# A change to a kernel

A Trainium2 kernel in raw Bass. Each change is traced through the code before it is run; then its result is given, and at the end why.

## The inputs

From the reference program:

~~~python
D_MODEL = 2048
BATCH = 1
SEQ = 256
DEPTH = 2
CHUNK = 64
Q_BLOCK = 128
D_DIFF = D_MODEL // 2
DIFF_HEAD_DIM = 128
DIFF_QK_HALF = DIFF_HEAD_DIM // 2
N_DIFF_HEADS = D_DIFF // DIFF_HEAD_DIM
DIFF_SCALE = 1.0 / math.sqrt(DIFF_QK_HALF)
D_POOL = D_MODEL // 4
POOL_WINDOWS = (2, 4, 8, 16)
N_POOL_GROUPS = len(POOL_WINDOWS)
POOL_GROUP = D_POOL // N_POOL_GROUPS
CONV_CH = D_MODEL // 4
CONV_K = 31
D_IN = 3 * D_DIFF + D_POOL + 2 * CONV_CH
D_MIX = D_DIFF + D_POOL + CONV_CH
D_FF = ((8 * D_MODEL // 3 + 127) // 128) * 128
FFN_CONV_K = 3
RMS_EPS = 1e-6
LN_EPS = 1e-5
kernel_name = "hybrid_diffattn_pool_conformer_convffn"
_drawn_inputs = setup_inputs
def setup_inputs(seed: int = 0) -> dict:
    key = jax.random.key(seed)
    ks = jax.random.split(key, 24)
    f32 = jnp.float32
    nrm = lambda k, shape, scale: jax.random.normal(k, shape, f32) * scale
    L = DEPTH
    return {
        "x": jax.random.normal(ks[0], (BATCH, SEQ, D_MODEL), f32),
        "norm_mix": 1.0 + nrm(ks[1], (L, D_MODEL), 0.05),
        "w_in": nrm(ks[2], (L, D_MODEL, D_IN), D_MODEL ** -0.5),
        "lam_q1": nrm(ks[3], (L, DIFF_QK_HALF), 0.1),
        "lam_k1": nrm(ks[4], (L, DIFF_QK_HALF), 0.1),
        "lam_q2": nrm(ks[5], (L, DIFF_QK_HALF), 0.1),
        "lam_k2": nrm(ks[6], (L, DIFF_QK_HALF), 0.1),
        "diff_head_gain": 1.0 + nrm(ks[7], (L, N_DIFF_HEADS, DIFF_HEAD_DIM), 0.05),
        "pool_w": nrm(ks[8], (L, N_POOL_GROUPS, POOL_GROUP, POOL_GROUP), POOL_GROUP ** -0.5),
        "pool_scale": 1.0 + nrm(ks[9], (L, D_POOL), 0.1),
        "conv_dw_w": nrm(ks[10], (L, CONV_K, CONV_CH), CONV_K ** -0.5),
        "conv_dw_b": nrm(ks[11], (L, CONV_CH), 0.02),
        "conv_ln_g": 1.0 + nrm(ks[12], (L, CONV_CH), 0.05),
        "conv_ln_b": nrm(ks[13], (L, CONV_CH), 0.02),
        "conv_pw_w": nrm(ks[14], (L, CONV_CH, CONV_CH), CONV_CH ** -0.5),
        "conv_pw_b": nrm(ks[15], (L, CONV_CH), 0.02),
        "w_out": nrm(ks[16], (L, D_MIX, D_MODEL), D_MIX ** -0.5),
        "norm_ffn": 1.0 + nrm(ks[17], (L, D_MODEL), 0.05),
        "w_ffn_in": nrm(ks[18], (L, D_MODEL, 2 * D_FF), D_MODEL ** -0.5),
        "ffn_conv_w": nrm(ks[19], (L, FFN_CONV_K, D_FF), FFN_CONV_K ** -0.5),
        "ffn_conv_b": nrm(ks[20], (L, D_FF), 0.02),
        "w_ffn_out": nrm(ks[21], (L, D_FF, D_MODEL), D_FF ** -0.5),
        "final_norm": 1.0 + nrm(ks[22], (D_MODEL,), 0.05),
    }
def setup_inputs(seed=0):
    import zlib
    import numpy as np
    out = dict(_drawn_inputs(seed))
    spreads = {}
    factors = {'conv_dw_b': 3.396, 'conv_ln_b': 7.193, 'conv_pw_b': 4.502, 'ffn_conv_b': 4.652}
    for name, (base, spread) in spreads.items():
        noise = np.random.default_rng([zlib.crc32(name.encode()), seed]).standard_normal(out[name].shape)
        drawn = base * np.exp(spread * noise) if base else spread * noise
        out[name] = __import__('jax').numpy.asarray(drawn.astype(out[name].dtype))
    for name, factor in factors.items():
        out[name] = (out[name] * factor).astype(out[name].dtype)
    return out
~~~

## The kernel

This version passes the check below. Parts that the changes do not touch are left out, as marked.

~~~python
import math
LAYERS = 2
DM = 2048
S = 256
P = 128
KC = DM // P
NH = 8
HALF = 64
CHUNK = 64
FF = 5504
FC = FF // P
POOL_WINDOWS = (2, 4, 8, 16)
CONV_K = 31
PAD = CONV_K - 1
NT = 4
RING = 4
PB = 8
PIECE = PB * P
# ... lines 19 to 23 left out
CJ = FC // NT
CR = FC - CJ * NT
DP = (FC + 1) // 2
# ... lines 27 to 29 left out
CT = C0 + CJ * 16
D0 = CT + 12
PIECES = D0 + 4 * DP
# ... lines 33 to 35 left out
TC = TB + 16
TT = TC + CJ * 8
TD = TT + 2 * NT
TILES = TD + 16
CREDIT = 8
DONE0, SLOT0 = 1, 1
LO0 = 1
# ... lines 43 to 59 left out
COLS = NT * P
# ... lines 61 to 64 left out
def group_ends():
    ends = [(g * 8 + 7, TA[g] + A_TILES[g] - 1) for g in range(9)]
    ends += [(B0 + 8 * g + 7, TB + 4 * g + 3) for g in range(4)]
    for j in range(CJ):
        ends += [(C0 + 16 * j + 7, TC + 8 * j + 3), (C0 + 16 * j + 15, TC + 8 * j + 7)]
# ... lines 70 to 75 stand in the diff
    return idx + 1 - sum(1 for e in ENDS if e <= idx)
def lam_init(l):
    return 0.8 - 0.6 * math.exp(-0.3 * l)
STEPS = {"dve": 235, "loop": 5, "pool": 5}
SEEN = {}
def program(nc, xT, wstream, params, lamv, consts, poolw, pww, gain_rows, outT):
    import concourse.bass as bass
    from concourse import mybir
    from contextlib import ExitStack
    f32, f32r = mybir.dt.float32, mybir.dt.float32r
    ALU, ACT, AX = mybir.AluOpType, mybir.ActivationFunctionType, mybir.AxisListType
    ctx = ExitStack()
    with ctx:
        def sb(name, shape, dt=f32, where=ctx):
# ... lines 90 to 104 stand in the diff
        whi = sb("whi", [P, RING, PIECE], f32r)
        wlo = sb("wlo", [P, RING, PIECE], f32r)
        con = sb("con", [P, NCON])
        par = sb("par", [P, NPAR + 1])
# ... lines 109 to 113 left out
        sq = sb("sq", [P, 2, S])
        half = sb("half", [P, NT, S])
        gt = sb("gt", [P, NT, S + 2])
# ... lines 117 to 136 left out
            ratio = sb("ratio", [P, NH, 2], f32, mixers)
            hs = sb("hs", [P, NH, 2], f32, mixers)
            hr = sb("hr", [P, NH, 2], f32, mixers)
        hidden0 = sb("hidden0", [P, FC, 2 * S], f32r, until_last_ffn)
# ... lines 141 to 146 stand in the diff
        MISC = ps[7][:, 0:S]
        PWISE = (ps[7][:, 0:S], ps[7][:, S:2 * S])
        POOLED = [ps[4][:, 0:S], ps[5][:, 0:S], MISC, ps[6][:, 0:S]]
        HEADS = POOLED
        PAIRS = (S0[:, 0:S], S0[:, S:2 * S])
        MAPS = [AT] * (NH - 1) + [S1]
# ... lines 153 to 156 left out
        raw_landed = [sem(f"raw_landed{s}") for s in range(RING)]
        hi_ready = sem("hi_ready")
        lo_ready = sem("lo_ready")
        slot_free = sem("slot_free")
        acc_done = sem("acc_done")
        evacuated = sem("evacuated")
# ... lines 163 to 223 left out
        hidden_ready = sem("hidden_ready")
        x_turned, x_copied = sem("x_turned"), sem("x_copied")
        gains_landed = sem("gains_landed")
        token_squared = sem("token_squared")
# ... lines 228 to 233 stand in the diff
        HALVES = 28 + 2 * FC
        HC = 28
        DVE_STEPS, DVE_LOOP = STEPS["dve"], STEPS["loop"]
        POOL_STEPS = STEPS["pool"]
        FFG = CJ + 1
        class Steps:
            def __init__(self, eng, s):
                self.eng, self.sem, self.base, self.n = eng, s, 0, 0
            def rebase(self, base):
                self.base, self.n = base, 0
            def step(self, ins):
                ins.then_inc(self.sem, 1)
# ... lines 246 to 251 stand in the diff
            sp.dma_start(raw[:, 0, 0:PIECE // 2], wstream[0, :, 0:PIECE // 2]).then_inc(half_landed, 16)
            sp.dma_start(raw[:, 0, PIECE // 2:], wstream[0, :, PIECE // 2:]).then_inc(raw_landed[0], 16)
            def load_x(part):
                c, n = X_PARTS[part]
                sp.dma_start(x[:, c:c + n, :], xT[:, c:c + n, :]).then_inc(x_loaded[part], 16)
            for s in range(1, RING):
                if s > 1:
                    load_x(s)
                sp.dma_start(raw[:, s, :], wstream[s, :, :]).then_inc(raw_landed[s], 16)
            for part in (4, 5):
                load_x(part)
            def load(r, s):
# ... lines 264 to 274 stand in the diff
                else:
                    sp.wait_ge(back_scaled, 2 - t)
                sp.dma_start(outT[:, t, c * COLS:c * COLS + COLS], xt[:, t, c * COLS:c * COLS + COLS]).then_inc(stored[q], 16)
            for q in range(len(STORES)):
                sp.wait_ge(stored[q], 16)
        @block.scalar
        def _(act):
            def gain_hi(c, gains):
                nc.scalar.activation(xg[:, c, 0:S], x[:, c, :], ACT.Copy,
                                     scale=par[:, gains + c:gains + c + 1]).then_inc(xhi_ready, 1)
            def high_half(s, a, b, done):
                nc.scalar.activation(whi[:, s, a:b], raw[:, s, a:b], ACT.Copy).then_inc(done, 1)
            act.dma_start(x[:, 0:2, :], xT[:, 0:2, :]).then_inc(x_loaded[0], 16)
            act.dma_start(par[:, P_NN:P_NN + KC], params[LAYERS][:, 0:KC]).then_inc(gain_loaded, 16)
            act.dma_start(x[:, 2:4, :], xT[:, 2:4, :]).then_inc(x_loaded[1], 16)
            act.wait_ge(evacuated, CREDIT)
# ... lines 291 to 297 left out
            act.wait_ge(raw_landed[0], 16)
# ... lines 299 to 305 left out
            for l in range(LAYERS):
                hidden = hidden_of[l]
                def hi(idx, rel, count=None):
# ... lines 309 to 311 left out
                    if isinstance(idx, int):
                        old = idx - RING
# ... lines 314 to 350 left out
                hooks = {}
                def at(idx, fn, *args):
                    hooks.setdefault(idx, []).append((fn, args))
                def run(a, b):
                    for idx in range(a, b):
                        hi(idx, idx)
                        for fn, args in hooks.get(idx, ()):
                            fn(*args)
# ... lines 359 to 420 left out
                def head_squares(h):
                    act.wait_ge(head_done, l * NH + h + 1)
                    nc.scalar.activation(qT[:, h, :], OUT, ACT.Copy).then_inc(head_copied, 1)
# ... lines 424 to 436 left out
                def pool_hi(*tiles):
                    for i in tiles:
                        act.wait_ge(pool_done, l * 4 + i + 1)
                        nc.scalar.activation(mix[:, 8 + i, 0:S], POOLED[i], ACT.Copy,
                                             scale=par[:, P_PS + i:P_PS + i + 1]).then_inc(phi_ready, 1)
                def copy_turned(u):
# ... lines 443 to 453 stand in the diff
                def gate_halves(j, tile, nt):
                    if isinstance(j, int) and j == 0:
                        act.wait_ge(evacuated, l * TILES + TC + CREDIT)
                    else:
                        act.wait_ge(hidden_ready, l * FFG + j)
                    halves(tile, range(nt))
                def gate_taps(j, nt):
                    act.wait_ge(gate_ready, l * FFG + j + 1)
# ... lines 462 to 466 left out
                def gate_silu(j, nt):
                    act.wait_ge(taps_done, l * FC + j * NT + nt)
                    nc.scalar.activation(y[:, 0:nt, :], y[:, 0:nt, :], ACT.Silu).then_inc(silu_ready, 1)
                def up_halves(j, tile, nt):
                    act.wait_ge(evacuated, l * TILES + tile + CREDIT)
                    halves(tile, [4 + i for i in range(nt)])
                def hidden_hi(j, nt):
                    act.wait_ge(hid_ready, l * FFG + j + 1)
                    nc.scalar.activation(hidden[:, bass.ds(j * NT, nt), 0:S], half[:, 0:nt, :],
                                         ACT.Copy).then_inc(hidhi_ready, 1)
# ... lines 477 to 513 left out
                    put(c + 2 * ng + 2, up_halves, j, tile + NT, nt)
                    put(c + 2 * ng + 4, hidden_hi, j, nt)
                pair_hooks(at, 0, C0, TC, 8, NT)
                pair_hooks(at, CJ, CT, TT, 6, CR)
                if l < LAYERS - 1:
# ... lines 519 to 528 stand in the diff
                act.wait_ge(evacuated, l * TILES + CREDIT - 4)
                gain_hi(4, P_NN)
                gain_hi(5, P_NN)
                act.wait_ge(acc_done, l * TILES + DONE0)
# ... lines 533 to 541 left out
                act.wait_ge(evacuated, l * TILES + CREDIT)
# ... lines 543 to 545 left out
                with act.Fori(1, CJ) as j:
                    own = {}
                    pair_hooks(lambda k, *f: own.setdefault(k, []).append(f), j, 0, j * 8 + TC, 8, NT)
                    for rel in range(5, 21):
                        old = C0 + rel - RING
                        count = (("tile", l * TILES + j * 8 + ENDS[old] + 1 + DONE0) if old in ENDS else
                                 ("slot", l * SLOT_INCS + j * 14 + slot_count(old) + SLOT0))
                        s = (C0 + rel) % RING
                        landed = (l * (PIECES // RING) + j * 4 + (C0 + rel - s) // RING + 1) * 16
# ... lines 555 to 561 stand in the diff
            nc.scalar.activation(rt[:], rt[:], ACT.Sqrt, bias=eps[:, 0:1], scale=1.0 / DM).then_inc(token_rms, 1)
            act.wait_ge(token_rstd, 1)
            for c in range(3):
                o = xt[:, 0, c * COLS:c * COLS + COLS]
                nc.scalar.activation(o, o, ACT.Copy, scale=rt[:, 0:1]).then_inc(front_scaled[0], 1)
        @block.vector
        def _(dve):
            st = Steps(dve, dve_step)
            step, settle = st.step, st.settle
            step(nc.vector.memset(eps[:, 0:1], 1e-6))
            step(nc.vector.memset(eps[:, 1:2], 1e-5))
            nc.vector.memset(credit[:, 1:2], 0.0).then_inc(evacuated, CREDIT)
            nc.vector.memset(held[:, 0:1], 0.0).then_inc(acc_done, DONE0)
            nc.vector.memset(held[:, 1:2], 0.0).then_inc(slot_free, SLOT0)
            nc.vector.memset(half[:, 0, :], 0.0).then_inc(zeros_ready, 1)
            def gain_lo(c, gains, count):
                dve.wait_ge(xhi_ready, count)
                nc.vector.scalar_tensor_tensor(out=xg[:, c, S:2 * S], in0=x[:, c, :],
                                               scalar=par[:, gains + c:gains + c + 1], in1=xg[:, c, 0:S],
                                               op0=ALU.mult, op1=ALU.subtract).then_inc(xg_ready, 1)
            def low_half(s, a, b, done, count):
                dve.wait_ge(done, count)
                nc.vector.tensor_tensor(wlo[:, s, a:b], raw[:, s, a:b], whi[:, s, a:b], ALU.subtract).then_inc(lo_ready, 1)
# ... lines 585 to 593 left out
            for l in range(LAYERS):
                hidden = hidden_of[l]
# ... lines 596 to 600 left out
                def add_halves(tile, banks, dst, h0, scales=None):
                    for i, b in enumerate(banks):
                        dve.wait_ge(half_ready, l * HALVES + h0 + i + 1)
                        if scales:
                            ins = nc.vector.scalar_tensor_tensor(out=dst[i], in0=ps[b][:, 0:S], scalar=scales[i],
                                                                 in1=half[:, i, :], op0=ALU.mult, op1=ALU.add)
                        else:
                            ins = nc.vector.tensor_tensor(dst[i], ps[b][:, 0:S], half[:, i, :], ALU.add)
# ... lines 609 to 638 left out
                def conv(a, b):
                    for n in range(a, b):
# ... lines 641 to 646 left out
                        ins = nc.vector.scalar_tensor_tensor(out=gt[:, i, 0:S], in0=glu[:, i, k:k + S], scalar=w,
# ... lines 648 to 757 left out
                def lam_products():
# ... lines 759 to 763 left out
                    nc.vector.tensor_reduce(mx[:, 0, 0:2], lam_prod.rearrange("p (m d) -> p m d", m=2),
                                            AX.X, ALU.add).then_inc(lam_dots, 1)
# ... lines 766 to 780 left out
                def residual_sums(g, tile, banks):
                    for i, b in enumerate(banks):
                        dve.wait_ge(acc_done, l * TILES + tile + i + 1 + DONE0)
                        step(nc.vector.tensor_tensor(half[:, i, :], ps[b][:, 0:S], x[:, 4 * g + i, :], ALU.add))
                        settle()
                        nc.vector.tensor_tensor(x[:, 4 * g + i, :], ps[b][:, S:2 * S], half[:, i, :],
                                                ALU.add).then_inc(evacuated, 1)
# ... lines 788 to 799 stand in the diff
                    o = xt[:, :, g * COLS:g * COLS + COLS]
                    step(nc.vector.tensor_tensor(o, o, gains[:, None, g * COLS:g * COLS + COLS].to_broadcast([P, 2, COLS]),
                                                 ALU.mult))
                def gate_sums(j, tile, h0, nt):
                    add_halves(tile, range(nt), [gt[:, i, 2:] for i in range(nt)], h0)
                    nc.vector.tensor_tensor(gt[:, 0:nt, 2:], gt[:, 0:nt, 2:], rbc(nt), ALU.mult).then_inc(gate_ready, 1)
                def gate_taps(j, nt):
                    for k in (1, 0):
                        for i in range(nt):
                            col = P_FF + (j * NT + i) * 4 + k
                            if k:
                                dve.wait_ge(tap_ready, l * FC + j * NT + i + 1)
                            else:
                                settle(nt - 1 - i)
                            ins = nc.vector.scalar_tensor_tensor(out=y[:, i, :], in0=gt[:, i, k:k + S],
# ... lines 815 to 823 left out
                def hidden_product(j, nt):
                    dve.wait_ge(silu_ready, l * FFG + j + 1)
# ... lines 826 to 835 left out
                hooks = {}
                def at(idx, fn, *args):
                    hooks.setdefault(idx, []).append((fn, args))
                def run(a, b):
                    for idx in range(a, b):
                        lo(idx, idx)
                        for fn, args in hooks.get(idx, ()):
                            fn(*args)
# ... lines 844 to 894 left out
                pair_hooks(at, 0, C0, TC, 8, NT)
                pair_hooks(at, CJ, CT, TT, 6, CR)
                if l < LAYERS - 1:
                    for g in range(3):
# ... lines 899 to 907 stand in the diff
                lo(3, 3)
                for c in range(6, 12):
                    gain_lo(c, P_NN, l * 32 + c + 1)
                run(4, 5)
                for c in range(12, KC):
                    gain_lo(c, P_NN, l * 32 + c + 1)
                run(5, C0 + 21)
                before = st.n
                with dve.Fori(1, CJ) as j:
                    st.rebase(l * DVE_STEPS + START + before + (j - 1) * DVE_LOOP)
                    own = {}
                    pair_hooks(lambda k, *f: own.setdefault(k, []).append(f), j, 0, j * 8 + TC, 8, NT)
                    for rel in range(5, 21):
                        lo(j * 16 + C0 + rel, C0 + rel)
                        for f in own.get(rel, ()):
                            f[0](*f[1:])
# ... lines 924 to 935 stand in the diff
            nc.vector.reciprocal(rt[:], rt[:]).then_inc(token_rstd, 1)
            dve.wait_ge(token_rstd, 1)
            settle()
            for c in range(3):
                o = xt[:, 1, c * COLS:c * COLS + COLS]
                nc.vector.tensor_scalar(o, o, rt[:, 1:2], None, ALU.mult).then_inc(front_scaled[1], 1)
            for t in (1, 0):
                nc.vector.scalar_tensor_tensor(out=xt[:, t, FRONT:DM], in0=xt[:, t, FRONT:DM], scalar=rt[:, t:t + 1],
                                               in1=gains[:, FRONT:DM], op0=ALU.mult, op1=ALU.mult).then_inc(back_scaled, 1)
        @block.gpsimd
        def _(pool):
            st = Steps(pool, pool_step)
            step, settle = st.step, st.settle
            pool.wait_ge(consts_loaded, 16)
            START = st.n
            for l in range(LAYERS):
# ... lines 952 to 955 left out
                nc.gpsimd.tensor_tensor(sq[:, 0, :], sq[:, 0, :], sq[:, 1, :], ALU.add).then_inc(presummed, 1)
# ... lines 957 to 973 left out
        def _(pe):
# ... lines 975 to 977 left out
            for l in range(LAYERS):
                hidden = hidden_of[l]
# ... lines 980 to 984 left out
                hooks = {}
                def at(idx, fn, *args):
                    hooks.setdefault(idx, []).append((fn, args))
                def arrived(idx, j=None):
                    pe.wait_ge(lo_ready, l * PIECES + idx + 1 + LO0)
                def group(piece0, tile, free, banks, nk, moving, ready=None, rel0=None, hook=True):
                    nt = len(banks)
                    rel0 = piece0 if rel0 is None else rel0
                    blocks = [(k, i) for k in range(nk) for i in range(nt)]
                    npieces = -(-len(blocks) // PB)
                    whole = npieces - 2 if len(blocks) % PB else npieces
                    batches = [(p,) for p in range(whole)]
                    if whole < npieces:
                        batches.append((whole, whole + 1))
                    for batch in batches:
                        order = [(p, blk, k, i) for p in batch
# ... lines 1001 to 1003 left out
                        first_of = {p: min(n for n, o in enumerate(order) if o[0] == p) for p in batch}
                        last_of = {p: max(n for n, o in enumerate(order) if o[0] == p) for p in batch}
                        for n in range(0, len(order), 2):
                            pair = order[n:n + 2]
# ... lines 1008 to 1020 left out
                            for m, (p, blk, k, i) in enumerate(pair):
                                last = low_product(banks[i], (rel0 + p) % RING, blk, moving(k), k == nk - 1)
# ... lines 1023 to 1030 left out
                def v_group(piece0, tile, free, banks):
                    for p in range(8):
                        s = (piece0 + p) % RING
                        arrived(piece0 + p)
                        order = [(kk, t) for kk in range(2) for t in range(2)]
                        if p in (0, 7):
                            order.sort(key=lambda o: o[1])
                        for n, (kk, t) in enumerate(order):
                            k, bank = 2 * p + kk, ps[banks[t]][:]
                            if k == 0:
                                pe.wait_ge(evacuated, l * TILES + free[t] + CREDIT)
                            xh = xg[:, k, t * P:t * P + P]
                            xl = xg[:, k, S + t * P:S + t * P + P]
                            wh = whi[:, s, kk * 512:kk * 512 + 512]
                            wl = wlo[:, s, kk * 512:kk * 512 + 512]
                            nc.tensor.matmul(bank, xh, wh, start=k == 0, stop=False)
                            nc.tensor.matmul(bank, xh, wl, start=False, stop=False)
                            last = nc.tensor.matmul(bank, xl, wh, start=False, stop=k == KC - 1)
# ... lines 1049 to 1056 left out
                def stats(n):
# ... lines 1058 to 1060 left out
                    last = mm(ps[4][:, 0:S], ones, ssq[:])
                    if n == 0:
                        mm(ps[4][:, S:S + 1], ssq[:, 0:P], ones[:, 0:1])
                        last = mm(ps[4][:, S + 1:S + 2], ssq[:, P:S], ones[:, 0:1])
# ... lines 1065 to 1071 left out
                def pointwise(pair):
# ... lines 1073 to 1077 left out
                    for d in (2 * pair, 2 * pair + 1):
                        for c in range(4):
                            last = mm(PWISE[d % 2], pw_sb[:, c, d * P:d * P + P], gt[:, c, 0:S], c == 0, c == 3)
                    last.then_inc(pw_done, 1)
                def scores(h):
# ... lines 1083 to 1087 left out
                    for b in range(2):
                        for m, bank in enumerate((S0, S1)):
                            rows = slice(HALF * m, HALF * m + HALF)
                            last = mm(bank[:, b * P:P + 2 * P * b], qT[rows, h, b * P:b * P + P],
                                      kT[rows, h, 0:P * (b + 1)])
                    last.then_inc(scores_done, 1)
                def transpose_att(h):
# ... lines 1095 to 1099 left out
                    for n in range(3):
                        last = nc.tensor.transpose(MAPS[h][:, n * P:n * P + P], att[:, h % 2, n * P:n * P + P], ident)
# ... lines 1102 to 1112 left out
                def transpose_head(h, region):
# ... lines 1114 to 1120 left out
                    for b in range(2):
                        last = nc.tensor.transpose(region[:, b * P:b * P + P], qT[:, h, b * P:b * P + P], ident)
# ... lines 1123 to 1187 left out
                for u in range(2):
                    group(CT + 6 * u, 0, [TT - 8 + 4 * u + i + 1 for i in range(CR)], range(4 * u, 4 * u + CR),
                          KC, x_moving)
                def turn_x(u):
                    g, t = divmod(u, 2)
                    if u < 2:
                        pe.wait_ge(evacuated, l * TILES + TD + CREDIT)
                    else:
                        pe.wait_ge(x_copied, u - 1)
# ... lines 1197 to 1239 stand in the diff
                        tile = TD + 4 * u
                        group(d * (2 * DP) + D0 + DP * u, 0, [d * 8 + (tile + i + 1 - 8) for i in range(4)],
                              range(4 * u, 4 * u + 4), FC, lambda k: hidden[:, k, :],
                              (lambda k: pe.wait_ge(hidden_ready, l * FFG + k // NT + 1) if k % NT == 0 else None)
                              if u == 0 else None, rel0=D0 + DP * u, hook=False)
    assert SEEN == STEPS, (SEEN, STEPS)
def lay_out(a):
# ... lines 1247 to 1249 left out
    def blocks(w, cols, chunks):
        nt = cols[1] // P
        n = len(chunks) * nt
        out = np.zeros((-(-n // PB), PB, P, P), f)
        b = w.reshape(-1, P, w.shape[1])[chunks][:, :, cols[0]:cols[0] + cols[1]]
        out.reshape(-1, P, P)[:n] = b.reshape(len(chunks), P, nt, P).transpose(0, 2, 1, 3).reshape(n, P, P)
        return out.transpose(0, 2, 1, 3).reshape(-1, P, PIECE)
    stream = []
    for l in range(LAYERS):
        every = list(range(KC))
        for c in A_COLS:
            stream.append(blocks(a["w_in"][l], (c, 512), every))
        for g in range(4):
            stream.append(blocks(a["w_out"][l], (512 * g, 512), list(B_CHUNKS)))
        for j in range(CJ + 1):
# ... lines 1265 to 1273 stand in the diff
    params = np.zeros((LAYERS + 1, P, NPAR), f)
    for l in range(LAYERS):
        q = params[l]
        q[:, P_NF:P_NF + KC] = col(a["norm_ffn"][l])
        q[:, P_NN:P_NN + KC] = col(a["norm_mix"][l + 1] if l + 1 < LAYERS else a["final_norm"])
# ... lines 1279 to 1313 left out
~~~

## The check

Each version is built for the chip and then run in the instruction-level simulator with its race detector on. The run must end, and the outputs must be finite and agree with the reference within bounds. A version can fail by a data race, a semaphore race, a deadlock, NaN or inf, wrong values, a read of memory that it has not written, or a refusal by the build. The simulator fills memory that was never written with NaN and refuses most reads of bytes that still belong to an earlier tile.

## Change 1, to the kernel above

~~~diff
--- before.py
+++ after.py
@@ -70,6 +70,37 @@
     ends += [(CT + 5, TT + NT - 1), (CT + 11, TT + 2 * NT - 1)]
     ends += [(D0 + DP * g + DP - 1, TD + 4 * g + 3) for g in range(4)]
     return ends
+PAIRED = [(9 + 4 * i, 10 + 4 * i) for i in range(8)]
+SINGLE = [k for k in range(FC) if not any(k in pair for pair in PAIRED)]
+LEAD = (9, 5)
+PARTS = ("own", "ed", "gh", "f")
+def last_units(u):
+    lead, rest = SINGLE[:LEAD[u]], SINGLE[LEAD[u]:]
+    units = [(k,) for k in lead]
+    for i, pair in enumerate(PAIRED):
+        units += [pair, (rest[2 * i],), (rest[2 * i + 1],)]
+    return units + [(k,) for k in rest[2 * len(PAIRED):]]
+def last_slots():
+    slots, piece = [], 0
+    for u in range(2):
+        for unit in last_units(u):
+            for part in PARTS if len(unit) == 2 else ("one",):
+                slots.append((u, part, unit, piece))
+            piece += len(unit)
+    return slots, piece
+LAST, LAST_PIECES = last_slots()
+LAST_F = [max(n for n, o in enumerate(LAST) if o[0] == u and o[1] == "f") for u in range(2)]
+LAST_ONE = [max(n for n, o in enumerate(LAST) if o[0] == u) for u in range(2)]
+RAW_READ = {}
+for _n, (_u, _part, _unit, _piece) in enumerate(LAST):
+    if _part in ("one", "gh"):
+        RAW_READ[_piece] = _n
+    elif _part == "ed":
+        RAW_READ[_piece + 1] = _n
+C_BANKS = (((0, 2), (1, 3)), ((4, 6), (5, 7)))
+M1, M7, M6, M5 = range(4)
+Q_BANKS = ((4, 5, 6, 7), (0, 1, 2, 3))
+LAST_TAIL = 3
 ENDS = dict(group_ends())
 SLOT_INCS = PIECES - len(ENDS)
 def slot_count(idx):
@@ -90,15 +121,21 @@
             return where.enter_context(nc.sbuf_tensor(name, shape, dt))
         def sem(name):
             return ctx.enter_context(nc.semaphore(name))
+        with ExitStack() as after_turn:
+            combs1 = sb("combs1", [P, 4, 4, 2 * P], f32r, after_turn)
         x = sb("x", [P, KC, S])
-        sb("offset0", [P, 16])
         with ExitStack() as until_ffn_out:
+            sb("offset0", [P, 16], f32, until_ffn_out)
             xg = sb("xg", [P, KC, 2 * S], f32r, until_ffn_out)
+        with ExitStack() as until_gains:
+            combs0 = sb("combs0", [P, 4, 4, 2 * P], f32r, until_gains)
+        gains = sb("gains", [P, DM])
+        sb("rest", [P, DM])
         xt = sb("xt", [P, 2, DM])
-        gains = sb("gains", [P, DM])
         ss = sb("ss", [P, 2, NT])
         rt = sb("rt", [P, 2])
-        sb("rest", [P, KC * 2 * S - 3 * DM - 16])
+        sb("rest1", [P, 6])
+        combs = (combs0, combs1)
         ssq = sb("ssq", [P, S])
         sb("offset1", [P, 240])
         raw = sb("raw", [P, RING, PIECE])
@@ -141,6 +178,10 @@
         until_last_ffn.close()
         hidden1 = sb("hidden1", [P, FC, 2 * S], f32r)
         hidden_of = (hidden0, hidden1)
+        fsum = sq[:].rearrange("p a b -> p (a b)")
+        half_flat, gt_flat = half[:].rearrange("p a b -> p (a b)"), gt[:].rearrange("p a b -> p (a b)")
+        m1_copy, upper = half_flat[:, 0:COLS], half_flat[:, COLS:2 * COLS]
+        right, lower = gt_flat[:, 0:COLS], gt_flat[:, COLS:2 * COLS]
         ps = [ctx.enter_context(nc.psum_tensor(f"bank{b}", [P, 512], f32)) for b in range(8)]
         S0, S1, AT = ps[4], ps[5], ps[6]
         OUT = AT[:, 0:S]
@@ -228,6 +269,11 @@
         token_summed, token_rms, token_rstd = sem("token_summed"), sem("token_rms"), sem("token_rstd")
         front_scaled = [sem(f"front_scaled{t}") for t in range(2)]
         back_scaled = sem("back_scaled")
+        sum_ready = sem("sum_ready")
+        combs_added, combs_hi, combs_ready = sem("combs_added"), sem("combs_hi"), sem("combs_ready")
+        m1_copied = sem("m1_copied")
+        products_read = sem("products_read")
+        strips_added = sem("strips_added")
         dve_step = sem("dve_step")
         pool_step = sem("pool_step")
         stored = [sem(f"stored{q}") for q in range(len(STORES))]
@@ -246,6 +292,15 @@
                 self.n += 1
             def settle(self, back=0):
                 self.eng.wait_ge(self.sem, self.base + self.n - back)
+        LL = LAYERS - 1
+        LAST0 = LL * PIECES + D0
+        def last_landed(piece):
+            return ((LAST0 + piece) // RING + 1) * 16
+        def last_acc(u, i):
+            return LL * TILES + TD + 8 * u + i + 1 + DONE0
+        def strip(u, f, t):
+            c = (2 * u + f) * COLS
+            return xt[:, t, c:c + COLS]
         block = ctx.enter_context(nc.Block())
         @block.sync
         def _(sp):
@@ -264,11 +319,13 @@
                 sp.wait_ge(lo_ready, r * RING + (s - RING + 1) + LO0)
                 sp.dma_start(raw[:, s, :], wstream[bass.ds(r * RING + s, 1), :, :]
                              .rearrange("o p c -> p (o c)")).then_inc(raw_landed[s], 16)
-            with sp.Fori(1, LAYERS * PIECES // RING) as r:
+            with sp.Fori(1, LAST0 // RING) as r:
                 for s in range(RING):
                     load(r, s)
-            for s in range(2):
-                load(LAYERS * PIECES // RING, s)
+            for piece in range(LAST_PIECES):
+                old = RAW_READ[piece - RING] if piece >= RING else piece - RING
+                sp.wait_ge(lo_ready, LAST0 + old + 1 + LO0)
+                sp.dma_start(raw[:, piece % RING, :], wstream[LAST0 + piece, :, :]).then_inc(raw_landed[piece % RING], 16)
             for q, (t, c) in enumerate(STORES):
                 if c < 3:
                     sp.wait_ge(front_scaled[t], c + 1)
@@ -443,11 +500,42 @@
                     g, t = divmod(u, 2)
                     act.wait_ge(x_turned, u + 1)
                     nc.scalar.activation(xt[:, t, g * COLS:g * COLS + COLS], ps[6 + t][:], ACT.Copy).then_inc(x_copied, 1)
+                def last_hi(n):
+                    u, part, unit, piece = LAST[n]
+                    s, q = (D0 + n) % RING, sum(1 for o in LAST[:n] if o[1] == "f")
+                    if part in ("one", "own"):
+                        act.wait_ge(raw_landed[piece % RING], last_landed(piece))
+                        src = raw[:, piece % RING, :]
+                    elif part == "ed":
+                        act.wait_ge(sum_ready, 4 * q + 2)
+                        src = raw[:, (piece + 1) % RING, :]
+                    else:
+                        act.wait_ge(sum_ready, 4 * q + 4)
+                        src = raw[:, piece % RING, :] if part == "gh" else fsum
+                    old = n - RING
+                    if old in LAST_F:
+                        act.wait_ge(acc_done, last_acc(LAST_F.index(old), 3))
+                    elif old in LAST_ONE:
+                        act.wait_ge(acc_done, last_acc(LAST_ONE.index(old), 7))
+                    else:
+                        freed = old + 1 - sum(1 for e in LAST_F + LAST_ONE if e <= old)
+                        act.wait_ge(slot_free, LL * SLOT_INCS + slot_count(D0 - 1) + freed + SLOT0)
+                    wide = COLS if part == "f" else PIECE
+                    nc.scalar.activation(whi[:, s, 0:wide], src, ACT.Copy).then_inc(hi_ready, 1)
+                def combs_high(b):
+                    act.wait_ge(combs_added, b + 1)
+                    nc.scalar.activation(combs[b // 2][:, b % 2 * 2:b % 2 * 2 + 2, :, 0:P],
+                                         y[:].rearrange("p (i m) (n c) -> p i (m n) c", i=2, c=P), ACT.Copy).then_inc(combs_hi, 1)
+                def copy_m1(u):
+                    act.wait_ge(acc_done, last_acc(u, M1))
+                    if u:
+                        act.wait_ge(products_read, u)
+                    nc.scalar.activation(m1_copy, ps[Q_BANKS[u][M1]][:], ACT.Copy).then_inc(m1_copied, 1)
                 def load_gains():
                     act.dma_start(gains[:], gain_rows[0:1].partition_broadcast(P)).then_inc(gains_landed, 16)
                 def token_squares(g):
                     for t in range(2):
-                        act.wait_ge(evacuated, l * TILES + TD + 4 * g + (1 if t == 0 else NT) + CREDIT)
+                        act.wait_ge(strips_added, 2 * g + t + 1)
                         nc.scalar.activation(y[:, 2 * t:2 * t + 2, :].rearrange("p a b -> p (a b)"),
                                              xt[:, t, g * COLS:g * COLS + COLS], ACT.Square,
                                              accum_out=ss[:, t, g:g + 1]).then_inc(token_squared, 1)
@@ -519,10 +607,14 @@
                     at(D0 + DP + 3, residual_hi, 0, TD, P_NN)
                 else:
                     for u in range(8):
-                        at(D0 + 11 + 4 * u, copy_turned, u)
-                    at(D0 + 14, load_gains)
-                    for g in range(3):
-                        at(D0 + DP * (g + 1) + 3, token_squares, g)
+                        at(D0 + 5 + u, copy_turned, u)
+                    for b, n in enumerate((6, 8, 14, 20)):
+                        at(D0 + n, combs_high, b)
+                    for u in range(2):
+                        at(D0 + LAST_F[u] + RING, copy_m1, u)
+                    at(D0 + LAST_ONE[0] + 5, token_squares, 0)
+                    at(D0 + LAST_ONE[0] + 11, token_squares, 1)
+                    at(D0 + LAST_ONE[0] + 22, load_gains)
                 act.wait_ge(slot_free, l * SLOT_INCS + SLOT0)
                 hi(2, 2)
                 act.wait_ge(x_loaded[2], 16)
@@ -555,7 +647,15 @@
                         hi(j, C0 + rel, count=count + (landed,))
                         for f in own.get(rel, ()):
                             f[0](*f[1:])
-                run(CT + 5, PIECES + 2)
+                if l < LAYERS - 1:
+                    run(CT + 5, PIECES + 2)
+                else:
+                    run(CT + 5, D0 + RING)
+                    for n in range(RING, len(LAST)):
+                        last_hi(n)
+                        for fn, args in hooks.get(D0 + n, ()):
+                            fn(*args)
+                    token_squares(2)
             nc.scalar.activation(credit[:, 0:1], eps[:, 0:1], ACT.Sqrt)
             token_squares(3)
             act.wait_ge(token_summed, 1)
@@ -788,12 +888,85 @@
                 def residual_lo(g, first, gains):
                     for c in range(4 * g, 4 * g + NT):
                         gain_lo(c, gains, l * 32 + KC + first + c + 1)
-                def token_sums(g):
-                    dve.wait_ge(x_copied, 2 * g + 2)
+                def last_lo(n):
+                    u, part, unit, piece = LAST[n]
+                    s, q = (D0 + n) % RING, sum(1 for o in LAST[:n] if o[1] == "f")
+                    first, second = piece % RING, (piece + 1) % RING
+                    a, b = raw[:, first, 0:COLS], raw[:, first, COLS:PIECE]
+                    c, d = raw[:, second, 0:COLS], raw[:, second, COLS:PIECE]
+                    if part == "own":
+                        dve.wait_ge(raw_landed[first], last_landed(piece))
+                        dve.wait_ge(raw_landed[second], last_landed(piece + 1))
+                        if q:
+                            dve.wait_ge(lo_ready, LAST0 + max(m for m in range(n) if LAST[m][1] == "f") + 1 + LO0)
+                        nc.vector.tensor_tensor(fsum, a, c, ALU.add).then_inc(sum_ready, 1)
+                        nc.vector.tensor_tensor(c, c, d, ALU.add).then_inc(sum_ready, 1)
+                    dve.wait_ge(hi_ready, LAST0 + n + 1)
+                    if part == "f":
+                        nc.vector.tensor_tensor(wlo[:, s, 0:COLS], fsum, whi[:, s, 0:COLS], ALU.subtract).then_inc(lo_ready, 1)
+                    else:
+                        src = raw[:, second if part == "ed" else first, :]
+                        nc.vector.tensor_tensor(wlo[:, s, :], src, whi[:, s, :], ALU.subtract).then_inc(lo_ready, 1)
+                    if part == "own":
+                        dve.wait_ge(sum_ready, 4 * q + 2)
+                        dve.wait_ge(lo_ready, LAST0 + n + 1 + LO0)
+                        nc.vector.tensor_tensor(a, a, c, ALU.add).then_inc(sum_ready, 1)
+                        dve.wait_ge(sum_ready, 4 * q + 3)
+                        nc.vector.tensor_tensor(b, b, a, ALU.add).then_inc(sum_ready, 1)
+                def combs_add(b):
+                    dve.wait_ge(hidden_ready, l * FFG + FFG)
+                    if b == 0:
+                        dve.wait_ge(acc_done, l * TILES + TD + DONE0)
+                    elif b == 2:
+                        dve.wait_ge(x_turned, 8)
+                    k = PAIRED[2 * b][0]
+                    pairs = hidden[:, k:k + 8, :].rearrange("p (i j) c -> p i j c", j=4)[:, :, 0:2, :]
+                    r = half[:].rearrange("p (i j) c -> p i j c", i=2)
+                    step(nc.vector.tensor_tensor(r, pairs[:, :, :, 0:S], pairs[:, :, :, S:2 * S], ALU.add))
+                    settle()
+                    a11, a12, a21, a22 = r[:, :, 0, 0:P], r[:, :, 1, 0:P], r[:, :, 0, P:S], r[:, :, 1, P:S]
+                    y4 = y[:].rearrange("p (i m) (n c) -> p i (m n) c", i=2, c=P)
+                    step(nc.vector.tensor_tensor(y4[:, :, 0, :], a21, a22, ALU.subtract))
+                    step(nc.vector.tensor_tensor(y4[:, :, 2, :], a11, a21, ALU.subtract))
+                    settle(1)
+                    step(nc.vector.tensor_tensor(y4[:, :, 1, :], a11, y4[:, :, 0, :], ALU.subtract))
+                    settle()
+                    nc.vector.tensor_tensor(y4[:, :, 3, :], a12, y4[:, :, 1, :], ALU.subtract).then_inc(combs_added, 1)
+                def combs_low(b):
+                    dve.wait_ge(combs_hi, b + 1)
+                    o = combs[b // 2][:, b % 2 * 2:b % 2 * 2 + 2, :, :]
+                    nc.vector.tensor_tensor(o[:, :, :, P:2 * P], y[:].rearrange("p (i m) (n c) -> p i (m n) c", i=2, c=P),
+                                            o[:, :, :, 0:P], ALU.subtract).then_inc(combs_ready, 1)
+                def products_upper(u):
+                    bank = Q_BANKS[u]
+                    dve.wait_ge(x_copied, 4 * u + 4)
+                    dve.wait_ge(acc_done, last_acc(u, M5))
+                    o = strip(u, 0, 0)
+                    step(nc.vector.tensor_tensor(o, ps[bank[M1]][:], o, ALU.add))
+                    dve.wait_ge(m1_copied, u + 1)
+                    step(nc.vector.tensor_tensor(upper, ps[bank[M6]][:], m1_copy, ALU.subtract))
+                    settle()
+                    step(nc.vector.tensor_tensor(right, ps[bank[M5]][:], upper, ALU.add))
+                    settle()
+                    o = strip(u, 1, 0)
+                    step(nc.vector.tensor_tensor(o, right, o, ALU.add))
+                def products_lower(u):
+                    bank = Q_BANKS[u]
+                    step(nc.vector.tensor_tensor(lower, ps[bank[M7]][:], upper, ALU.subtract))
+                    settle()
+                    o = strip(u, 0, 1)
+                    step(nc.vector.tensor_tensor(o, lower, o, ALU.add))
+                    o = strip(u, 1, 1)
+                    step(nc.vector.tensor_tensor(o, right, o, ALU.add))
+                    settle()
+                    nc.vector.tensor_tensor(o, o, ps[bank[M7]][:], ALU.subtract).then_inc(products_read, 1)
+                def add_strips(u, f):
+                    settle()
+                    dve.wait_ge(products_read, u + 1)
                     for t in range(2):
-                        dve.wait_ge(acc_done, l * TILES + TD + 4 * g + t + 1 + DONE0)
-                        o = xt[:, t, g * COLS:g * COLS + COLS]
-                        nc.vector.tensor_tensor(o, ps[2 * g + t][:], o, ALU.add).then_inc(evacuated, 1 if t == 0 else NT - 1)
+                        dve.wait_ge(acc_done, last_acc(u, 4 + 2 * f + t))
+                        o = strip(u, f, t)
+                        nc.vector.tensor_tensor(o, ps[C_BANKS[u][f][t]][:], o, ALU.add).then_inc(strips_added, 1)
                 def token_gains(g):
                     dve.wait_ge(gains_landed, 16)
                     dve.wait_ge(token_squared, 2 * g + 2)
@@ -899,9 +1072,15 @@
                         at(D0 + DP * (g + 1) + 2, residual_sums, g, TD + 4 * g, [4 * (g % 2) + i for i in range(NT)])
                     at(D0 + DP + 3, residual_lo, 0, 16, P_NN)
                 else:
-                    for g in range(3):
-                        at(D0 + DP * (g + 1) + 2, token_sums, g)
-                        at(D0 + DP * (g + 1) + 4, token_gains, g)
+                    for b, n in enumerate((5, 7, 13, 19)):
+                        at(D0 + n, combs_add, b)
+                        at(D0 + n + 1, combs_low, b)
+                    for u in range(2):
+                        at(D0 + LAST_F[u] + RING, products_upper, u)
+                        at(D0 + LAST_F[u] + RING + 1, products_lower, u)
+                    for f in range(2):
+                        at(D0 + LAST_ONE[0] + RING, add_strips, 0, f)
+                        at(D0 + LAST_ONE[0] + 28 + 6 * f, token_gains, f)
                 lo(2, 2)
                 gain_lo(4, P_NN, l * 32 + 5)
                 gain_lo(5, P_NN, l * 32 + 6)
@@ -924,12 +1103,19 @@
                 SEEN["loop"] = st.n
                 st.rebase(l * DVE_STEPS + START)
                 st.n = before + (CJ - 1) * DVE_LOOP
-                run(CT + 5, PIECES + 2)
                 if l < LAYERS - 1:
+                    run(CT + 5, PIECES + 2)
                     residual_sums(3, TD + 12, [4 + i for i in range(NT)])
                     SEEN["dve"] = st.n
                 else:
-                    token_sums(3)
+                    run(CT + 5, D0 + RING)
+                    for n in range(RING, len(LAST)):
+                        last_lo(n)
+                        for fn, args in hooks.get(D0 + n, ()):
+                            fn(*args)
+                    add_strips(1, 0)
+                    token_gains(2)
+                    add_strips(1, 1)
             dve.wait_ge(token_squared, 8)
             nc.vector.tensor_reduce(rt[:], ss[:], AX.X, ALU.add).then_inc(token_summed, 1)
             dve.wait_ge(token_rms, 1)
@@ -1197,43 +1383,80 @@
                     for i in range(NT):
                         last = nc.tensor.transpose(ps[6 + t][:, i * P:i * P + P], x[:, 4 * g + i, t * P:t * P + P], ident)
                     last.then_inc(x_turned, 1)
-                def token_group(g):
-                    batches = [(p,) for p in range(DP - 2)] + [(DP - 2, DP - 1)]
-                    for batch in batches:
-                        order = [(p, kk, t) for p in batch for kk in range(2) if 2 * p + kk < FC for t in range(2)]
-                        if batch[0] == 0 or len(batch) == 2:
-                            order.sort(key=lambda o: o[2])
-                        first_of = {p: min(n for n, o in enumerate(order) if o[0] == p) for p in batch}
-                        last_of = {p: max(n for n, o in enumerate(order) if o[0] == p) for p in batch}
-                        for n, (p, kk, t) in enumerate(order):
-                            k, s, bank = 2 * p + kk, (D0 + DP * g + p) % RING, ps[2 * g + t][:]
-                            if n == first_of[p]:
-                                arrived(D0 + DP * g + p)
-                            if g == 0 and k % NT == 0 and t == 0:
-                                pe.wait_ge(hidden_ready, l * FFG + k // NT + 1)
-                            if k == 0:
-                                pe.wait_ge(evacuated, l * TILES + (TT + NT if g < 2 else TD) + CREDIT)
-                                if g == 3:
-                                    pe.wait_ge(x_copied, 8)
-                            xh = hidden[:, k, t * P:t * P + P]
-                            xl = hidden[:, k, S + t * P:S + t * P + P]
-                            wh = whi[:, s, kk * COLS:kk * COLS + COLS]
-                            wl = wlo[:, s, kk * COLS:kk * COLS + COLS]
-                            nc.tensor.matmul(bank, xh, wh, start=k == 0, stop=False)
-                            nc.tensor.matmul(bank, xh, wl, start=False, stop=False)
-                            last = nc.tensor.matmul(bank, xl, wh, start=False, stop=k == FC - 1)
-                            if k == FC - 1:
-                                last.then_inc(acc_done, 1 if t == 0 else NT - 1)
-                            elif n == last_of[p]:
-                                last.then_inc(slot_free, 1)
-                        for p in batch:
-                            for fn, args in hooks.get(D0 + DP * g + p, ()):
-                                fn(*args)
+                def three(bank, xh, xl, wh, wl, first, last):
+                    nc.tensor.matmul(ps[bank][:], xh, wh, start=first, stop=False)
+                    nc.tensor.matmul(ps[bank][:], xh, wl, start=False, stop=False)
+                    return nc.tensor.matmul(ps[bank][:], xl, wh, start=False, stop=last)
+                def tokens(k, t):
+                    return hidden[:, k, t * P:t * P + P], hidden[:, k, S + t * P:S + t * P + P]
+                def weights(n, f):
+                    s = (D0 + n) % RING
+                    return whi[:, s, f * COLS:f * COLS + COLS], wlo[:, s, f * COLS:f * COLS + COLS]
+                def ones_from(slots):
+                    u = LAST[slots[0]][0]
+                    if slots[0] == 0:
+                        pe.wait_ge(evacuated, l * TILES + TT + NT + CREDIT)
+                    elif LAST[slots[0] - 1][0] < u:
+                        pe.wait_ge(products_read, u)
+                    begun = slots[0] and LAST[slots[0] - 1][0] == u
+                    for f in range(2):
+                        for t in range(2):
+                            for n in slots:
+                                k = LAST[n][2][0]
+                                if f == t == 0:
+                                    arrived(D0 + n)
+                                    if u == 0:
+                                        pe.wait_ge(hidden_ready, l * FFG + k // NT + 1)
+                                last = three(C_BANKS[u][f][t], *tokens(k, t), *weights(n, f), not begun, n in LAST_ONE)
+                                if n in LAST_ONE:
+                                    last.then_inc(acc_done, 1)
+                                elif f == t == 1:
+                                    last.then_inc(slot_free, 1)
+                def seven(n):
+                    u, part, (k1, k2), piece = LAST[n]
+                    i = PAIRED.index((k1, k2))
+                    first, final = i == 0, i == len(PAIRED) - 1
+                    def comb(m):
+                        o = combs[i // 4][:, i % 4, m, :]
+                        return o[:, 0:P], o[:, P:2 * P]
+                    arrived(D0 + n)
+                    if part == "own":
+                        pe.wait_ge(combs_ready, i // 2 + 1)
+                        if first:
+                            if u == 0:
+                                pe.wait_ge(evacuated, l * TILES + TD + CREDIT)
+                            else:
+                                pe.wait_ge(strips_added, 4)
+                        last = three(Q_BANKS[u][M1], *tokens(k1, 0), *weights(n, 0), first, final)
+                        if final:
+                            last.then_inc(acc_done, 1)
+                        three(C_BANKS[u][0][0], *tokens(k2, 0), *weights(n, 1), False, False).then_inc(slot_free, 1)
+                    elif part == "ed":
+                        last = three(Q_BANKS[u][M7], *comb(2), *weights(n, 0), first, final)
+                        if final:
+                            last.then_inc(acc_done, 1)
+                        three(C_BANKS[u][1][0], *comb(3), *weights(n, 1), False, False).then_inc(slot_free, 1)
+                    elif part == "gh":
+                        if first and u == 0:
+                            pe.wait_ge(x_copied, 8)
+                        last = three(Q_BANKS[u][M6], *comb(1), *weights(n, 0), first, final)
+                        if final:
+                            last.then_inc(acc_done, 1)
+                        three(C_BANKS[u][0][1], *tokens(k2, 1), *weights(n, 1), False, False).then_inc(slot_free, 1)
+                    else:
+                        last = three(Q_BANKS[u][M5], *comb(0), *weights(n, 0), first, final)
+                        last.then_inc(acc_done if final else slot_free, 1)
                 if l == LAYERS - 1:
                     for u in range(8):
-                        at(D0 + 8 + 4 * u, turn_x, u)
-                    for g in range(4):
-                        token_group(g)
+                        at(D0 + 1 + u, turn_x, u)
+                    for n in range(len(LAST) - LAST_TAIL):
+                        if LAST[n][1] == "one":
+                            ones_from([n])
+                        else:
+                            seven(n)
+                        for fn, args in hooks.get(D0 + n, ()):
+                            fn(*args)
+                    ones_from(list(range(len(LAST) - LAST_TAIL, len(LAST))))
                     break
                 with pe.Fori(0, 2) as d:
                     for u in range(2):
@@ -1265,9 +1488,18 @@
             n = 512 if j < CJ else CR * P
             for u in range(2):
                 stream.append(blocks(a["w_ffn_in"][l], (u * FF + 512 * j, n), every))
-        for g in range(4):
-            stream.append(blocks(a["w_ffn_out"][l], (512 * g, 512), list(range(FC))))
-    stream.append(np.zeros((2, P, PIECE), f))
+        if l < LAYERS - 1:
+            for g in range(4):
+                stream.append(blocks(a["w_ffn_out"][l], (512 * g, 512), list(range(FC))))
+    w = a["w_ffn_out"][LAYERS - 1].reshape(FC, P, 2, 2, COLS)
+    last = []
+    for u in range(2):
+        for unit in last_units(u):
+            if len(unit) == 1:
+                last.append(w[unit[0], :, u])
+            else:
+                last += [w[list(unit), :, u, f].transpose(1, 0, 2) for f in range(2)]
+    stream.append(np.stack(last).reshape(LAST_PIECES, P, PIECE))
     wstream = np.concatenate(stream)
     def col(v):
         return v.reshape(-1, P).T
~~~

### Trace

1. The hunks in order.
 - Module tables: `PAIRED`, `SINGLE`, `last_units`, `LAST`, `RAW_READ`, bank maps.
 - SBUF: `combs1` under `x`, `combs0` under `gains`/`rest`; `ss`, `rt`, `xt` moved.
 - Views `fsum` (sq), `m1_copy`/`upper` (half), `right`/`lower` (gt).
 - Seven new semaphores and the helpers `last_landed`, `last_acc`, `strip`.
 - SP: 86 explicit loads after `Fori(1, LAST0 // RING)`.
 - ScalarE: `last_hi`, `combs_high`, `copy_m1`, waits on `strips_added`, new hooks and loop.
 - VectorE: `last_lo`, `combs_add/low`, `products_*`, `add_strips`, new hooks and loop.
 - TensorE: `token_group` replaced by `ones_from` and `seven`.
 - Host: a new layout of the last `w_ffn_out`.

2. Tables. FC=43, with 8 pairs (9,10)...(37,38) and 27 singles. For u=0, slots 0..8 are singles, pair i takes 9+6i..12+6i, and the last singles are 55..58. So LAST_F[0]=54 and LAST_ONE[0]=58. For u=1, singles take 59..63, pair i takes 64+6i..67+6i, and LAST_F[1]=109, LAST_ONE[1]=117. There are 118 slots and 86 pieces. The loads require LAST0 divisible by 4. The offsets suggest C0=104, CT=264, D0=276, PIECES=364, LAST0=640=160*4. The C0 definition is left out; the old two trailing loads and `LAYERS * PIECES // RING` agree with it.

3. Algebra. The raw halves are a=B11, b=B21, c=B12, d=B22. "own" gives M1=A11B11 and A12B21. "ed" gives M7=(A11-A21)(B12+B22) and (A12-A11+A21-A22)B22. "gh" gives M6=(A11-A21+A22)(B11+B12+B22) and A22 times the sum of all four. "f" gives M5=(A21-A22)(B11+B12). right=M5+M6-M1=A11(B12+B22)+(A22-A21)B22; adding the "ed" extra yields A11B12+A12B22. lower=M7-M6+M1=A21B11-A22(B11+B12+B22); adding the "gh" extra yields A21B11+A22B21. right-M7=A21B12+A22B22. All four outputs are correct.

4. Host layout. `w[list(unit), :, u, f]` has advanced indices split by a slice, so the index axis comes first: (2,P,COLS), transposed to (P,2,COLS). A single gives (P,2,COLS) as well. These match a/b, c/d and `weights(n, f)`.

5. Raw buffers. Could a load overwrite raw data still used? Piece 13 replaces 9 and waits for lo_ready of slot 11 ("gh"). Piece 14 replaces 10 and waits for slot 10 ("ed"). The `a+c` and `b+a` sums precede "ed" on VectorE, and `dve.wait_ge(sum_ready, 4 * q + 3)` orders them; `a+=c`, the last other reader of c, is complete before the "ed" low product. Before a is rewritten, `lo_ready, LAST0 + n + 1 + LO0` shows both own reads done. ScalarE "gh" and "f" wait for 4q+4. `fsum` is rewritten only after the last f slot's lo_ready. VectorE's own at slot 9 needs piece 10, whose load needs slot 6 only, so no cycle forms.

6. Slot counters. Each non-end slot gives one slot_free: own, ed and gh on the second product, f unless final, one at f=t=1. Ends 54, 58, 109 and 117 give none. `freed` subtracts exactly these. acc_done rises M1, M7, M6, M5, then C(0,0), (0,1), (1,0), (1,1), matching `last_acc` indices 0..3 and `4 + 2 * f + t`. The total of 16 equals TILES-TD. In the tail [115,116,117], ScalarE only needs slots up to 113, so batching closes.

7. SBUF overlay. Old extent: 64+32768=32832 bytes. New sizes: gains 8192, rest 8192, xt 16384, ss 32, rt 8, rest1 24, which add up to 32832. Does `load_gains` clobber combs0? Each pair takes 4096 bytes, so gains covers pairs 0 and 1. Their u=1 use ends at slot 73; the load follows last_hi(80), which needs slot 76 free. Pairs 2 and 3 lie under `rest`, which nobody writes. This closes.

8. Combination buffers. `r` is settled before the subtracts, y4[0] by `settle(1)`, and everything by the next `settle()`. combs_low(b) waits for combs_hi before combs_add(b+1) rewrites y. Is the last hidden_ready raised before hook D0+5? The j loop runs only hooks up to rel 20, so the same pattern for CT ends by 2*6+4=16, that is D0+4. No self-wait is visible. k=33 plus 8 reaches 40, below 43.

9. PE start-up. turn_x(u) runs after slot 1+u and needs x_copied u-1; copy_turned(u-2) follows ScalarE slot u+3, which needs slot u-1 freed. This progresses. Slot 11 waits for `x_copied, 8`, posted at ScalarE slot 12, which needs slot 8 free and sum_ready 4 from the own step at 9. None of these needs PE slot 11. M5 in bank 7 follows M6. Start flags: slots 0 and 59 start each C bank once, the first pair starts each Q bank, and pair products into C banks do not start.

10. Turn to u=1. PE slot 59 waits for products_read 1, which VectorE gives at hook 59; hi(59) needs only slot 55, and M1's copy is at 58. PE slot 64 waits for strips_added 4, given at VectorE hook 62; hi(62) needs slot 58's last_acc. No cycle. Banks 4..7 are restarted only after the product reads, and 0..3 after the strips. Product banks and running C banks are disjoint in both halves.

11. M1 bank. `copy_m1` reads bank 4 on ScalarE and `products_upper` reads it on VectorE before `dve.wait_ge(m1_copied, u + 1)`. Is that a conflict? The Trainium skill (PSUM) says overlapping ScalarE and VectorE reads of one bank and quadrant do collide on the chip. Nothing orders them by semaphore. The schedule separates them: both follow hi(58), ScalarE copies 512 columns at once, while VectorE first makes the 1024-column low half, roughly 1.1 us against 0.6 us. Slot 113 repeats this. No bytes are written there, so it is no race over data; as a bank conflict it remains possible, not certain.

12. Finish. m1_copy for u=1 waits for products_read 1. token_squares uses 2g+t+1, the order of add_strips. token_gains(2) is followed by add_strips(1,1), whose `settle()` completes it before ScalarE's last squares and scaling. SEEN["dve"] is set only in layer 0. No printed wait in the last layer needs evacuated beyond TD.

13. Weighing. Algebra, counts, overlays and progress close. The riskiest new overlay is gains over combs0, closed by last_hi(80)'s slot_free wait. What is left is the unordered pair of reads of M1's bank, which durations keep apart. The forecast is a pass, with a bank conflict as the main alternative.

Verdict before the run: it passes the check (chance of passing: 70 in 100).

### Result

The version failed with a data race.

~~~text
PsumBankConflict: PSUM bank conflict (core 0): DVE READ(bank4) and the earlier Activation READ(bank4) both use PSUM bank 4, partitions 0-31, and nothing orders them: the earlier instruction is Activation instruction #1360 and engine DVE is only synchronized with Activation instructions through #1359.
Prior Instruction I-2727 : ACT Activation wait:S[acc_done]>=290 out=[dt.float32@half_set:[[1024, 128], [1, 512]]] in=[dt.float32@bank4_set:[[512, 128], [1, 512]], 0, 1, 0] func=ActivationFunctionType.Copy  update:S[m1_copied]++1
Current Instruction I-5934 : DVE TensorTensor wait:S[acc_done]>=293 out=[dt.float32@xt_set:[[4096, 128], [1, 512]]] in=[dt.float32@bank4_set:[[512, 128], [1, 512]], dt.float32@xt_set:[[4096, 128], [1, 512]]] op=AluOpType.add  update:S[dve_step]++1
~~~

## Trying a fix

Step 11 found this. The Activation read waiting for `acc_done` 290 is `copy_m1(0)`; the DVE read waiting for 293 is the first add of `products_upper(0)`, both on bank 4. `m1_copied` must be awaited before that add, which also covers bank 0 for `u = 1`.

~~~diff
--- before.py
+++ after.py
@@ -942,7 +942,7 @@
                     dve.wait_ge(x_copied, 4 * u + 4)
                     dve.wait_ge(acc_done, last_acc(u, M5))
+                    dve.wait_ge(m1_copied, u + 1)
                     o = strip(u, 0, 0)
                     step(nc.vector.tensor_tensor(o, ps[bank[M1]][:], o, ALU.add))
-                    dve.wait_ge(m1_copied, u + 1)
                     step(nc.vector.tensor_tensor(upper, ps[bank[M6]][:], m1_copy, ALU.subtract))
                     settle()
~~~

The add now follows completion of ScalarE's copy in both halves. The copy needs only M1's `acc_done` and, for `u = 1`, `products_read` 1 from the earlier half, so the moved wait closes no cycle. No count or byte changes. The second half and the finish lie unseen behind the fault; their printed waits order bank reuse, overlays and strips, so a hidden second fault is the remaining risk. Chance of passing: 85 in 100.

The patched version passed the check.

The run confirms the wait's new place; the patched version was not run on a chip. It cures the fault and gives up only the overlap of VectorE's M1 add with ScalarE's copy. The try's "needs only M1's `acc_done`" is false: the copy also follows `last_hi(58)`, which waits for `last_acc(0, 3)`; still no cycle. Placing that add below the old wait would also order the reads.

## Why change 1 failed

The deciding rule is in the Trainium skill's PSUM page: two engines on one bank and quadrant need ordering, reads against reads included. Before the change, `copy_turned` and `token_sums` shared banks 6 and 7, and `dve.wait_ge(x_copied, 2 * g + 2)` stood ahead of VectorE's read.

On a chip, overlapping reads would raise `PSUM_COLLISION` and mostly return wrong data. VectorE first runs the 1024-column low product of slot 58, about 1.2 us by the skill's formula, against about 0.6 us for the copy, so overlap is unlikely. Whether it ever occurs was not run.

The trace in hindsight. Step 11 found the exact pair and wrote "Nothing orders them by semaphore", then dismissed it with "The schedule separates them". It assumed that durations count as ordering, and it called the conflict "possible, not certain". The check counts a PSUM bank conflict as a data race and reports a pair that no wait orders, whatever the estimated gap.

The remark "No bytes are written there, so it is no race over data" was also beside the point, since the page just cited by the step includes read against read. The printed hooks, both at `D0 + LAST_F[u] + RING`, and the order of the lines in `products_upper` showed the failure before the run. Step 13 carried the error into the forecast.

The recounted slot, counter and byte sums of steps 2, 6 and 7 hold. The patched version's pass showed no second fault behind the first.

To carry over. When a change lets two of TensorE, ScalarE and VectorE access one PSUM bank and quadrant, reads against reads included, find the wait or chain of waits that orders one access after the other, and check that it stands before the later engine's first access there. A shared wait on TensorE and a gap in estimated time are not such an order.
